# A change to a kernel

A Trainium2 kernel in Tile. Each change is traced through the code before it is run; then its result is given, and at the end why.

## The inputs

From the reference program:

~~~python
D_MODEL = 1024
BATCH = 1
SEQ = 256
DEPTH = 2
CHUNK = 64
Q_BLOCK = 128
ROPE_BASE = 10000.0
LN_EPS = 1e-5
NEG = -1e30
RET_HEADS = 4
RET_DIM = 64
RET_W = RET_HEADS * RET_DIM
MLA_HEADS = 8
MLA_NOPE = 64
MLA_ROPE = 32
MLA_V = 64
MLA_Q_RANK = 256
MLA_KV_RANK = 128
MLA_W = MLA_HEADS * MLA_V
MLSTM_HEADS = 4
MLSTM_DIM = 64
MLSTM_W = MLSTM_HEADS * MLSTM_DIM
MLSTM_CONV = 4
MIX_W = RET_W + MLA_W + MLSTM_W
IN_SIZES = (RET_W, RET_W, RET_W, RET_W, MLA_Q_RANK, MLA_KV_RANK, MLA_ROPE, MLSTM_W, MLSTM_W, MLSTM_W, MLSTM_W, MLSTM_HEADS, MLSTM_HEADS)
IN_IS_VALUE = (False, False, True, False, False, False, False, False, False, True, False, False, False)
D_IN = sum(IN_SIZES)
D_FF = 2816
N_EXPERTS = 8
TOP_K = 2
D_FF_EXPERT = 3584
N_DENSE = (DEPTH + 1) // 2
N_MOE = DEPTH // 2
DN_ALPHA = (2 * DEPTH) ** 0.25
DN_BETA = (8 * DEPTH) ** -0.25
kernel_name = 'hybrid_retention_mla_mlstm_moe_block'
~~~

The reference program's inputs, by name, type and shape:

~~~text
x: float32 [1, 256, 1024]
w_in: float32 [2, 1024, 2472]
ret_gn_w: float32 [2, 256]
mla_q_norm_w: float32 [2, 256]
mla_w_uq: float32 [2, 256, 768]
mla_kv_norm_w: float32 [2, 128]
mla_w_ukv: float32 [2, 128, 1024]
mlstm_conv_w: float32 [2, 4, 512]
mlstm_conv_b: float32 [2, 512]
mlstm_b_i: float32 [2, 4]
mlstm_b_f: float32 [2, 4]
mlstm_gn_w: float32 [2, 256]
w_out: float32 [2, 1024, 1024]
ln1_w: float32 [2, 1024]
ln1_b: float32 [2, 1024]
ffn_w_gate: float32 [1, 1024, 2816]
ffn_w_up: float32 [1, 1024, 2816]
ffn_w_down: float32 [1, 2816, 1024]
moe_router: float32 [1, 1024, 8]
moe_w_gate: float32 [1, 8, 1024, 3584]
moe_w_up: float32 [1, 8, 1024, 3584]
moe_w_down: float32 [1, 8, 3584, 1024]
ln2_w: float32 [2, 1024]
ln2_b: float32 [2, 1024]
~~~

## The kernel

This version passes the check below. Parts that the changes do not touch are left out, as marked.

~~~python
import math
from contextlib import ExitStack
import numpy as np
import concourse.bass as bass
import concourse.tile as tile
from concourse import mybir
from concourse.bass import ds
from concourse._compat import with_exitstack
F32 = mybir.dt.float32
F32R = mybir.dt.float32r
BF16 = mybir.dt.bfloat16
I32 = mybir.dt.int32
AF = mybir.ActivationFunctionType
OP = mybir.AluOpType
AX = mybir.AxisListType
P = 128
S = 256
D = 1024
KT = D // P
# ... lines 20 to 31 left out
MHL, MHM = 6, 4
# ... lines 33 to 38 left out
BEHF = 1
FINE = 8
BEHR = 0
KEEP = {2, 4, 6, 7, 8, 10, 11, 12, 13, 14, 19, 25, 26, 27, 29, 31, 33, 36, 38, 40, 44, 46, 54, 56, 59, 61, 63, 64, 67, 69, 74, 75, 78, 84, 85, 86, 87, 88, 90, 97, 101, 103, 106, 108, 110, 112, 113, 115, 116, 117, 119, 122, 123, 124, 125, 129, 131, 132, 135, 137, 139, 142, 144, 146, 147, 149, 150, 152, 157, 159, 162, 165, 169, 171, 173, 175, 177, 178, 179, 182, 183, 185, 187}
BEHL = ((0, 0), (0, 1), (1, 0))
WR = (20, 55, 90)
XPOOL = ((0, 0), (0, 1), (1, 1))
RSH = (0, 1)
RXS = (1,)
CF = 0
WF = 0
WM = 5
WARM_NS = 60
W0 = 25
W00 = 60
LT = 1
LX = 11
W1 = 0
FDN = 7
WHERE = [None] * 4 + ["e1r"] * 5 + ["wp"] * (MHL - MHM) + ["eb"] * NEB
ONCE = ["xg0", "xg1", "xp"]
XG = ["xg%d" % i for i in (0, 2, 0, 2, 1, 3, 1, 3)]
CAP = 128
HALF = CAP // 2
GAPS = 32, 160, 160
SGM, HTB, OHB = 2, 1, 1
NS = D_FE // 512
ORDER = [(0, 4), (1, 5), (2, 6), (3, 7)]
UNITS = [(e, s) for pair in ORDER for s in range(NS) for e in pair]
LATS = [{
        "ln": 25450, "conv": 10850, "lf": 4300, "scan": 1800, "soft": 5750, "copy": 1150, "dw": 3950, "cw": 150,
        "norm": 7150, "cell": 14450, "center": 7150, "turned": 400, "top": 3550, "latent": 6600, "gif": 400,
        "latent_free": 10500, "turn_free": 1000, "c": 650, "ur_free": 1700, "pcl_free": 0, "u": 50,
        "conv_free": 5800, "mqk": 8650, "v_free": 1050, "v": 1700, "up_free": 0, "qk": 2950, "vm_free": 100,
        "vm": 250, "pt_free": 1250, "att_free": 4750, "att": 0, "cell_free": 650, "rot_free": 850, "rqk": 3700,
        "rv_free": 0, "rv": 1200, "ret_free": 14450, "ln_skip": 300, "p_latent": 0, "p_conv": 11, "p_rot": 9,
        "p_out": 9, "p_proj": 12, "p_gates": 2, "p_up": 2, "p_att": 10, "p_cell": 2, "p_cell_out": 8, "p_ret": 2,
        "p_ret_out": 9},
    {
        "ln": 106150, "conv": 2250, "lf": 3800, "scan": 12000, "soft": 4500, "copy": 1750, "dw": 2650, "cw": 5500,
        "norm": 7300, "cell": 22500, "center": 3150, "turned": 1450, "top": 2300, "latent": 5950, "gif": 650,
        "latent_free": 10400, "turn_free": 500, "c": 1450, "ur_free": 450, "pcl_free": 0, "u": 0,
        "conv_free": 6950, "mqk": 300, "v_free": 450, "v": 1400, "up_free": 2750, "qk": 2600, "vm_free": 1100,
        "vm": 1600, "pt_free": 1000, "att_free": 3250, "att": 500, "cell_free": 1150, "rot_free": 300, "rqk": 4700,
        "rv_free": 0, "rv": 1200, "ret_free": 140450, "ln_skip": 2000, "p_latent": 5, "p_conv": 3, "p_rot": 6,
        "p_out": 2, "p_proj": 12, "p_gates": 5, "p_up": 7, "p_att": 1, "p_cell": 9, "p_cell_out": 4, "p_ret": 2,
        "p_ret_out": 0}]
def host_constants():
# ... lines 87 to 104 left out
    for h in range(RH):
        g = math.log(1.0 - 2.0 ** (-5.0 - h))
        d = np.where(diff >= 0, np.exp(np.maximum(diff, 0) * g) * 0.125, 0.0).astype(f32)
        dec.append(d)
# ... lines 109 to 125 left out
    for k in KEPT + EARLY + [k for k in c if k not in KEPT + EARLY + LATE] + LATE:
        off[k] = (o, c[k].shape[1])
        o += c[k].shape[1]
        cols.append(c[k].astype(f32))
# ... lines 130 to 143 left out
        self.time = None
    def fire(self, drv, dt):
        self.time = drv.t + dt
class Driver:
# ... lines 148 to 158 left out
    def add(self, prio, gen):
        self.n += 1
        self.chains.append([prio, self.n, gen, W(), self.t])
    def free(self, dt):
        self.released.append(self.t + dt)
    def ready(self, c):
        w = c[3]
        r = c[4] + w.dt
        for e in w.ev:
            if e.time is None:
# ... lines 169 to 177 left out
    def run(self):
        while self.chains:
            when = [(self.ready(c), c) for c in self.chains]
            now = [c for r, c in when if r <= self.t]
            if not now:
                self.t = min(r for r, _ in when)
# ... lines 184 to 189 left out
            try:
                c[3] = next(c[2])
# ... lines 192 to 194 left out
class Feed:
    def __init__(self):
        self.pieces, self.there, self.places, self.ahead = [], [], {}, AHEAD
        self.halves, self.done, self.behind, self.conv, self.free = [], 0, [], CONV, 0
    def add(self, *pieces, place=None):
        self.pieces += [(f, place) for f in pieces]
    def load(self, n):
        while n > 0 and self.pieces:
            f, place = self.pieces[0]
            if place is not None and place not in self.places:
                return
            self.pieces.pop(0)
            piece = Piece(self, f(*([self.places[place]] if place else [])))
            self.there.append(piece)
            n -= 1
    def next(self):
        self.load(self.ahead + 1 - len(self.there))
        return self.there.pop(0)
    def split(self, n):
        while self.done < min(n, len(self.halves)):
# ... lines 215 to 219 left out
class Piece:
    def __init__(self, feed, make):
        self.feed, self.make, self.out, self.n = feed, make, [None, None], len(feed.halves)
        feed.halves += [(self, 0), (self, 1)]
    def __getitem__(self, i):
        self.feed.split(self.n + i + 1 + self.feed.conv)
        return self.out[i]
@with_exitstack
def tile_hybrid_block(
    ctx: ExitStack, tc: tile.TileContext,
    x, x_t, w_in, mla_w_uq, mla_w_ukv, small, vecs, w_out, ln1_w, ln1_b, ffn_wg, ffn_wu, ffn_wd,
    router, moe_wg, moe_wu, moe_wd, ln2_w, ln2_b, cst, out, stop=None, dbg=None,
):
    nc = tc.nc
    pe, act, dve, pool, sp = nc.tensor, nc.scalar, nc.vector, nc.gpsimd, nc.sync
    def enter(*a, **k):
        return ctx.enter_context(tc.tile_pool(*a, **k))
    def gap(pl, n, tag):
        pl.tile([P, n // 4], F32, tag=tag, bufs=1, name=tag)
    ring = enter(name="ring", bufs=NRING)
    whl = enter(name="whl", bufs=MHL)
    bigp = enter(name="bigp", bufs=4)
# ... lines 242 to 245 left out
    def big(shape, dtype=F32R):
        return bigp.tile([P] + shape, dtype, tag="big", name="big")
# ... lines 248 to 257 left out
    def piece(src, a, b, by_col=False, pair=None, raw=None, cut=None, fine=False):
# ... lines 259 to 268 left out
        elif cut is None:
            sp.dma_start(wv, src)
        else:
            sp.dma_start(wv[:, :a // 2], src[:, :a // 2])
            cut.append(lambda: sp.dma_start(wv[:, a // 2:], src[:, a // 2:]))
        def half(i):
# ... lines 275 to 281 left out
            with ExitStack() as st:
                for i_ in feed.behind if feed.done > feed.free else ():
                    st.enter_context(tc.issue_after(i_))
                if feed.done - 1 in KEEP:
                    st.enter_context(tc.issue_after(next(j for j in reversed(nc.cur_bb.bb.instructions) if j.engine == dve.engine)))
                for c in ([(slice(None), j) for j in range(a_)] if a_ > 1 else [(slice(None), slice(None), slice(j * 512, j * 512 + 512)) for j in range(2)]) if fine else [slice(None)]:
                    act.copy(hv[c], src_[c])
# ... lines 289 to 294 left out
    def next_pair(moe=False):
        if moe and len(pairs) > MHM:
            routes["spare"] = ["wp%d" % i for i in pairs[MHM:]]
            del pairs[MHM:]
        pairs.append(pairs.pop(0))
# ... lines 300 to 304 left out
    feed = Feed()
    cuts = []
    def mm3(ps, s, m, first, last):
        pe.matmul(ps, s[0], m[0], start=first, stop=False)
        pe.matmul(ps, s[0], m[1], start=False, stop=False)
        pe.matmul(ps, s[1], m[0], start=False, stop=last)
    def mm3r(ps, s, m, first, last):
        pe.matmul(ps, s[0], m[0], start=first, stop=False)
        pe.matmul(ps, s[1], m[0], start=False, stop=False)
        pe.matmul(ps, s[0], m[1], start=False, stop=last)
    def split_from_psum(hi, lo, ps):
        act.copy(hi, ps)
        dve.tensor_tensor(lo, ps, hi.bitcast(F32), op=OP.subtract)
    def warm(n, of=None):
        pz = bank()
        of = ident.bitcast(BF16) if of is None else of
        for _ in range(n):
# ... lines 322 to 325 left out
    def transposed_x(xT, t):
        for half in range(2):
            pt = bank()
            for j in range(4):
                k = half * 4 + j
                pe.transpose(pt[:, j * P:(j + 1) * P], x_sb[:, t, k * P:(k + 1) * P], ident)
            v = pt.rearrange("p (j n) -> p j n", j=4)
            split_from_psum(xT[0][:, half * 4:half * 4 + 4, t * P:(t + 1) * P],
                            xT[1][:, half * 4:half * 4 + 4, t * P:(t + 1) * P], v)
    def rstd_of(mp, dst, var, n, more=None):
        v = mp.tile([P, n], F32, tag="rs_v", bufs=3, name="rs_v")
        t_ = mp.tile([P, n], F32, tag="rs_t", bufs=3, name="rs_t")
        if more is None:
# ... lines 339 to 343 left out
        for _ in range(3):
# ... lines 345 to 371 left out
    def norm_shift(t, rs, lb, src=None, done=None):
        src = x_sb[:, t] if src is None else src
# ... lines 374 to 378 left out
    def bcast_row(mp, src, n, tag, bufs=1):
# ... lines 380 to 383 left out
    def new_xT(part):
        xTs[part] = [big([KT, S]) for _ in range(2)]
        return xTs[part]
    def turn_x(part):
        def f(t):
            if t == 0:
                new_xT(part)
            transposed_x(xTs[part], t)
        return f
    def mixer_weights(l):
# ... lines 394 to 397 left out
        def by_channel(c0):
            return [lambda: piece(win[:, :, c0:c0 + 256], KT, 256)]
        feed.add(*by_token(0, 424, cuts if l == 0 else None), *by_channel(424), *by_channel(680), *by_token(936, 512), *by_channel(1448),
                 *by_channel(1704), *by_token(1960, 512))
        feed.add(*[lambda k0=k0: piece(wo[:, k0:k0 + 2], 2, D, pair=pair_in_one) for k0 in (2, 4)])
        feed.add(*[lambda k0=k0: piece(wo[:, k0:k0 + 2], 2, D) for k0 in (6, 0)])
# ... lines 404 to 412 left out
    def mixer(l, mq, ml, tabs, then):
        LAT = LATS[l]
        drv = Driver()
        early = ExitStack()
        mp = early.enter_context(phase("m%da" % l))
# ... lines 418 to 420 left out
        qT, kT = [big([MH, S], F32)[:96] for _ in range(2)]
# ... lines 422 to 428 left out
        def m3(ps, s, m, first, last):
            mm(ps, s[0], m[0], first, False)
            mm(ps, s[0], m[1], False, False)
            mm(ps, s[1], m[0], False, last)
        def m3r(ps, s, m, first, last):
            mm(ps, s[0], m[0], first, False)
            mm(ps, s[1], m[0], False, False)
            mm(ps, s[0], m[1], False, last)
        def take(name="pm"):
            drv.taken += 1
            return bank(name)
# ... lines 440 to 476 left out
        if l == 0:
            xv2 = x_t.rearrange("(k p) n -> p k n", p=P)
            xr = ring.tile([P, PIECE], F32, tag="w", name="xr").rearrange("p (k n) -> p k n", k=KT)
            for j in range(4):
                hs_ = slice(2 * j, 2 * j + 2)
                sp.dma_start(xr[:, hs_], xv2[:, hs_])
                act.copy(xT[0][:, hs_], xr[:, hs_])
                dve.tensor_tensor(xT[1][:, hs_], xr[:, hs_], xT[0][:, hs_].bitcast(F32), op=OP.subtract)
                if j % 2 == 0:
                    feed.load(1)
                else:
                    cuts.pop()()
# ... lines 489 to 492 left out
        if l == 0:
            feed.load(1)
            cme, pc, rows = mixer_tables(0, mp, ml)
            sp.dma_start(ck, cst[:, :_NKEPT])
        for n in range(2):
            feed.load(1)
# ... lines 499 to 506 left out
        def next_piece():
            used[0] += 1
            for f in hooks.pop(used[0], []):
                f()
            return feed.next()
        def token_group(n, together, done):
            yield W(banks=2)
            outs = [take() for _ in range(2)]
            pcs = []
            order = [(t, k) for k in range(KT) for t in range(2)] if together else [(t, k) for t in range(2) for k in range(KT)]
            for t, k in order:
                if k // 4 >= len(pcs):
                    pcs.append(next_piece())
# ... lines 520 to 524 left out
                m3(outs[t][:, :n], xs(k, t), (p_[0][:, k % 2], p_[1][:, k % 2]), k == 0, k == KT - 1)
                if k == KT - 1:
                    done(t, outs[t])
                yield W()
        def channel_group(done):
            yield W(banks=1)
            pcs = next_piece()
            ps = take()
            for k in range(KT):
                for j in range(2):
                    p_ = pcs[k // 4]
                    m3r(ps[:, j * S:(j + 1) * S], [q[:, k % 4, j * P:(j + 1) * P] for q in p_],
                        (xT[0][:, k], xT[1][:, k]), k == 0 and j == 0, k == KT - 1 and j == 1)
                if k == KT - 1:
# ... lines 539 to 545 left out
        def latent(t, ps):
# ... lines 547 to 550 left out
            act.activation(sq, ps[:, :256], AF.Square, scale=1.0 / 16, accum_out=ss[:, 0:1])
            act.activation(sq[:, :128], ps[:, 256:384], AF.Square, scale=128 ** -0.5, accum_out=ss[:, 1:2])
            rs = ml.tile([P, 2], F32, tag="ssr", bufs=2, name="ssr")
            rstd_of(ml, rs, ss, 2)
            if (l, t) in BEHL:
                feed.behind = [nc.cur_bb.bb.instructions[-1]]
# ... lines 557 to 572 left out
            pt = take()
            for j in range(4):
                tr(pt[:, j * P:(j + 1) * P], cn[:, j * P:(j + 1) * P], ident)
            tsl = slice(t * P, (t + 1) * P)
            for j in range(2):
                act.mul(cqT[:, j, tsl], pt[:, j * P:(j + 1) * P], pc[:, 20 + j:21 + j])
            act.mul(ckT[:, tsl], pt[:, 256:384], pc[:, 22:23])
            dve.tensor_copy(kT[64:, :, tsl], pt[64:96, None, 384:512].to_broadcast([32, MH, P]))
# ... lines 581 to 585 left out
        def gates():
# ... lines 587 to 590 left out
            act.activation(lf, lf, AF.Exp, scale=-1.0)
# ... lines 592 to 594 left out
            pu = take()
            mm(pu[:4, :S], lf[:, 0], ntri, True, False)
            mm(pu[:4, P:S], lf[:, 1], ntri[:, :P], False, False)
            mm(pu[:4, :P], gif[:, 0, 0], ident, False, False)
            mm(pu[:4, P:S], gif[:, 1, 0], ident, False, True)
            ur = ml.tile([4, S], F32, tag="t1", bufs=T1, name="ur")
            mr = ml.tile([4, S], F32, tag="t1", bufs=T1, name="mr")
            dve.tensor_copy(ur, pu[:4, :S])
            dve.tensor_copy(nselr, C("nsel"))
            dve.tensor_tensor_scan(mr, ur, ur, -3.0e38, op0=OP.max, op1=OP.max)
            act.copy(mrs[:4, :S], mr)
            dve.tensor_tensor(mrs[32:36, :S], mr, mrs[:4, :S].bitcast(F32), op=OP.subtract)
            act.copy(mrs[:4, S:], mrs[:4, P:S].bitcast(F32))
            act.copy(mrs[32:36, S:], mrs[32:36, P:S].bitcast(F32))
            drv.free(LAT["ur_free"])
            yield W(dt=LAT["scan"], banks=1)
            pcl = take()
# ... lines 612 to 620 left out
            pv = pcl[:, :16].rearrange("p (t g h) -> p t g h", t=2, g=2)
            dve.tensor_copy(uc, pv[:, :, 0])
            act.activation(emt, pv[:, :, 1], AF.Exp)
# ... lines 624 to 627 left out
        def conv_done(g):
            def done(ps):
                drv.add(LAT["p_conv"], conv(g, ps))
            return done
        def conv(g, ps):
            y = mp.tile([P, 2, S], F32, tag="t2", bufs=T2, name="y")
            th = mp.tile([P, 2, S], F32, tag="t2", bufs=T2, name="th")
            for j in range(2):
                c = 2 * g + j
                src = ps[:, j * S:(j + 1) * S]
                act.activation(y[:, j], src, AF.Identity, scale=pc[:, 12 + c:13 + c], bias=pc[:, 16 + c:17 + c])
# ... lines 639 to 645 left out
            yield W(dt=LAT["conv"])
            act.activation(th, y, AF.Tanh, scale=0.5)
# ... lines 648 to 656 left out
        def cell_values_done(t, ps):
            act.copy(vaug[:, t, :, :64], ps[:, :256].rearrange("p (h e) -> p h e", h=4))
            act.activation(og[:, t], ps[:, 256:], AF.Tanh, scale=0.5)
# ... lines 660 to 663 left out
        def up():
            yield W(ev=ev_c, banks=2)
            prs = []
            for j in range(2):
                pr = take()
# ... lines 669 to 671 left out
                act.copy(raw, pr[:, :S])
                prs.append((pr, raw))
                yield W()
            for j in range(2):
                yield W(banks=1)
                pn = take()
# ... lines 678 to 681 left out
                for r in range(2):
                    act.copy(qT[:64, 4 * j + r:4 * j + r + 3:2], pn[64 * r:64 * r + 64].rearrange("p (i n) -> p i n", i=2))
                drv.free(LAT["up_free"])
                yield W(banks=1)
                pk = take()
# ... lines 687 to 701 left out
            for t in range(2):
                yield W(banks=1)
                pvm = take()
                mm(pvm, ckT[:, t * P:(t + 1) * P], ukv[:, 512:], True, True)
                act.copy(vm[:, t], pvm)
# ... lines 707 to 709 left out
        ev_att = [Ev() for _ in range(6)]
        scale = 96 ** -0.5
        units = [(0, 0), (0, 1), (1, 0), (1, 1), (1, 2), (1, 3)]
        def attention():
            while units:
                t, g = units.pop(0)
# ... lines 716 to 719 left out
                ps = take()
# ... lines 721 to 727 left out
                dve.tensor_scalar(mx[:, :nh], mx[:, :nh], -scale, None, op0=OP.mult)
# ... lines 729 to 731 left out
                for i in range(nh):
                    act.activation(prv[:, i], pv3[:, i], AF.Exp, scale=scale, bias=mx[:, i:i + 1], accum_out=sm[:, i:i + 1])
# ... lines 734 to 740 left out
                act.copy(pT, ps)
                yield W(dt=LAT["copy"], ev=[ev_vm])
# ... lines 743 to 750 left out
                split_from_psum(aT[0][:, k0:k0 + n2, t * P:(t + 1) * P], aT[1][:, k0:k0 + n2, t * P:(t + 1) * P],
# ... lines 752 to 757 left out
        def merged(src, dst, t, ev):
            pt = take()
            for j in range(2):
                tr(pt[:, j * P:(j + 1) * P], src[:, j * P:(j + 1) * P], ident)
            if t == 0:
                dst["all"] = mq.tile([P, 2, 2, 2, P], F32R, tag=dst["tag"], name="mT")
            dst[t] = [dst["all"][:, t, i] for i in range(2)]
            split_from_psum(dst[t][0], dst[t][1], pt[:, :256].rearrange("p (j n) -> p j n", j=2))
            drv.free(LAT["att_free"])
            ev.fire(drv, LAT["att"])
        def norm(src, wgts, dst, evs, lat):
# ... lines 769 to 777 left out
            for t in range(2):
# ... lines 779 to 784 left out
                os_.append(of)
# ... lines 786 to 791 left out
        ev_dw = [Ev() for _ in range(4)]
        def cell():
            while heads:
                h = heads.pop(0)
                j = h // 2
                yield W(banks=1, ev=[ev_u])
                ps = take()
# ... lines 799 to 815 left out
        def cell_out():
            yield W(banks=2, ev=ev_dw + [ev_v])
            pss = [take() for _ in range(2)]
# ... lines 819 to 831 left out
            for _ in range(2):
# ... lines 833 to 843 left out
        def rotation(g, ps):
            raw = mp.tile([P, 2, S], F32, tag="t2", bufs=T2, name="rraw")
            act.copy(raw, ps.rearrange("p (j n) -> p j n", j=2))
            yield W(dt=LAT["copy"])
# ... lines 848 to 859 left out
        def retention_values_done(t, ps):
            act.copy(rv[:, t], ps[:, :256])
            act.activation(rg[:, t], ps[:, 256:], AF.Tanh, scale=0.5)
# ... lines 863 to 868 left out
        ev_ar = [Ev() for _ in range(4)]
        def retain():
            while rheads:
                h = rheads.pop(0)
                yield W(banks=1, ev=ev_rqk)
                ps = take()
# ... lines 875 to 884 left out
        def retain_out():
            yield W(banks=1, ev=ev_ar + [ev_rv])
            ps = take()
            pv = ps.rearrange("p (t h e) -> p t h e", t=2, h=4)
            for h in range(4):
                hs = slice(h * 64, (h + 1) * 64)
                weigh(lambda t: pv[:, t, h], ars[h], rv[:, 0, hs], rv[:, 1, hs])
            drv.free(LAT["ret_free"])
            ev_ret[0].fire(drv, 0)
            yield from norm(lambda t, h: pv[:, t, h], [rg[:, 0], rg[:, 1]], rT, ev_rT, LAT["norm"])
# ... lines 895 to 905 left out
        def output(t):
            if t == 0:
                for k0 in range(2):
                    lwb.append(bcast_row(mq, (ln1_w, ln1_b)[k0][l], D, "m4", 2))
            yield W(banks=2)
            pmix = [take("pmix") for _ in range(2)]
# ... lines 912 to 915 left out
            for n in range(4):
# ... lines 917 to 925 left out
                if len(wo_pcs) <= n:
                    wo_pcs.append(next_piece())
# ... lines 928 to 944 left out
            if t == 1:
                feed.split_more(AT_END)
            residual_norm(mq, t, pmix, *lwb)
            if t == 1 and BEH:
                feed.behind = [nc.cur_bb.bb.instructions[-1]]
# ... lines 950 to 953 left out
        def end_early():
            yield W(ev=ev_att + ev_cell + ev_ret)
            early.close()
            if l == 1:
                m1s.close()
                feed.places["e1r"] = e1r.enter_context(phase("e1r"))
                feed.load(len(WHERE) + len(ONCE) - len(feed.there))
# ... lines 961 to 965 left out
        for _ in range(3):
            drv.add(LAT["p_att"], attention())
        for _ in range(2):
# ... lines 969 to 976 left out
    def ffn_weights():
# ... lines 978 to 980 left out
        for f2 in range(D_FF // 256):
            for w in (wg, wu):
                feed.add(lambda w=w, f2=f2: piece(w[:, :, f2 * 256:(f2 + 1) * 256], KT, 256, by_col=f2 > 0))
            feed.add(lambda pl, f2=f2: piece(wd[:, 2 * f2:2 * f2 + 2], 2, D, pair=pair_of(pl, FDN)), place="f0")
    def ffn(mp, then):
# ... lines 986 to 992 left out
        def down(t, hT, pw):
            for h in range(2):
                if seen[t] == 0:
                    acc[t][h] = bank("acc")
                mm3(acc[t][h], [q[:, t * P:(t + 1) * P] for q in hT],
                    [q[:, 0, h * 512:(h + 1) * 512] for q in pw], seen[t] == 0, seen[t] == nf - 1)
            seen[t] += 1
        def split(dst, src):
            act.copy(dst[0], src)
# ... lines 1002 to 1005 left out
        hTs = [new_h() for _ in range(2)]
        feed.conv = CF
        pg, pu, pdn = feed.next(), feed.next(), feed.next()
        sgs = []
        for t in range(2):
            if t == 1:
                warm(WF)
                transposed_x(xT, t)
                if BEHF:
                    feed.behind = [nc.cur_bb.bb.instructions[-1]]
                feed.conv = CONV
            ps = bank()
            for j, pw in enumerate((pg, pu)):
                for k in range(KT):
                    mm3(ps[:, j * S:(j + 1) * S], [q[:, k, t * P:(t + 1) * P] for q in xT],
                        [q[:, k % 4] for q in pw[k // 4]], k == 0, k == KT - 1)
            sg = mp.tile([P, S], F32, tag="sg", bufs=3, name="sg")
            act.activation(sg, ps[:, :S], AF.Silu)
            dve.tensor_tensor(sg, sg, ps[:, S:], op=OP.mult)
            sgs.append(sg)
        todo = []
        for f2 in range(1, nf // 2):
            if f2 == 3:
                bias = bias_logits(mp)
            if f2 in (3, 6):
                next(bias)
            prev = pdn
            pg, pu, pdn = feed.next(), feed.next(), feed.next()
            for i in range(2):
                ft = 2 * f2 + i
                ps = bank()
                for j, pw in enumerate((pg, pu)):
                    for k in range(KT):
                        mm3r(ps[:, j * S:(j + 1) * S], [q[:, k] for q in pw[i]],
                             (xT[0][:, k], xT[1][:, k]), k == 0, k == KT - 1)
                sg = mp.tile([P, S], F32, tag="sg", bufs=3, name="sg")
                hT = new_h()
                act.activation(sg, ps[:, :S], AF.Silu)
                dve.tensor_tensor(sg, sg, ps[:, S:], op=OP.mult)
                split(hT, sg)
                if ft == 2:
                    for t in range(2):
                        pt = bank()
                        for n in range(2):
                            pe.transpose(pt[:, n * P:(n + 1) * P], sgs[t][:, n * P:(n + 1) * P], ident)
                        for n in range(2):
                            split([q[:, t * P:(t + 1) * P] for q in hTs[n]], pt[:, n * P:(n + 1) * P])
                    todo += [(0, 0, hTs[0], prev[0]), (1, 0, hTs[0], prev[0]), (0, 1, hTs[1], prev[1]), (1, 1, hTs[1], prev[1])]
                else:
                    late = []
                    for d in todo:
                        if d[0] == 1 and d[1] >= nf - HOLD:
                            late.append(d)
                        else:
                            down(d[0], *d[2:])
                    todo = late
                todo += [(t, ft, hT, pdn[i]) for t in range(2)]
        feed.load(feed.ahead)
        for t in range(2):
            for d in todo:
                if d[0] == t:
                    down(t, *d[2:])
# ... lines 1068 to 1070 left out
    def moe_weights():
# ... lines 1072 to 1078 left out
        def add(src, a, b):
            where = place()
            fine = count[0] > 6 * len(UNITS) - FINE
            if where in ONCE:
                feed.add(lambda pl: piece(src, a, b, raw=(pl, "x" if where == "xp" else XG[ORDER[1][int(where[2])]]), pair=of_moe, fine=fine), place=where)
            elif where == "wp":
                spare[0] += 1
                feed.add(lambda pl, i=spare[0] % (MHL - MHM): piece(src, a, b, raw=(pl, routes["spare"][i]), pair=of_moe, fine=fine), place=where)
            elif where:
                feed.add(lambda pl: piece(src, a, b, raw="big" if where == "eb" else (pl, WHERE.count(where)), pair=of_moe, fine=fine), place=where)
            else:
                feed.add(lambda: piece(src, a, b, pair=of_moe, fine=fine))
# ... lines 1091 to 1096 left out
        def quarters(w):
# ... lines 1098 to 1103 left out
            def half(h):
                hv, lv = [q.rearrange("p (k n) -> p k n", k=2) for q in next_pair(True)]
                for k in range(2):
                    act.copy(hv[:, k], tv[:, k, h])
# ... lines 1108 to 1112 left out
        prev = None
        for e, s_ in UNITS:
            whole(wg[e], s_)
            whole(wu[e], s_)
            if prev:
                rows_(wd[prev[0]], prev[1])
            prev = (e, s_)
        add(wd[prev[0]][:, -4:-2], 2, D)
        feed.add(lambda: quarters(wd[prev[0]]))
# ... lines 1122 to 1125 left out
    slots = small_tile(4 * NE, "slots").rearrange("p (t e i) -> p t e i", t=2, i=2)
    slot = slots[:, :, :, 0]
    lgs = [(small_tile(NE, "lg%d" % t), small_tile(NE, "m8%d" % t)) for t in range(2)]
    routes = {}
    def split_x(t):
        xh, xl = routes["x"]
        for h in range(2):
            c = slice(h * 512, (h + 1) * 512)
            act.copy(xh[:, t, c], x_sb[:, t, c])
            (pool if (t, h) in XPOOL else dve).tensor_tensor(xl[:, t, c], x_sb[:, t, c], xh[:, t, c].bitcast(F32), op=OP.subtract)
    brow, crow = small_tile(NE, "brow"), small_tile(NE, "crow")
    def router_columns(pl):
        rt = pl.tile([P, KT, NE], F32, tag="rt", name="rt")
        act.dma_start(rt, router[0].rearrange("(k p) e -> p k e", p=P))
        return rt
    def route_tables(pl):
# ... lines 1142 to 1145 left out
        wcol = pl.tile([P, KT], F32, tag="wcol", name="wcol")
        act.dma_start(wcol, small[1][:, 31:])
        pool.tensor_tensor(rt, rt, wcol[:, :, None].to_broadcast([P, KT, NE]), op=OP.mult)
        routes["rt"], routes["tri"], routes["pool"] = rt, tri, pl
    def bias_logits(pl):
        cols = pl.tile([P, 2, KT], F32, tag="cols", name="cols")
        rt = router_columns(pl)
        shares = pl.tile([P, 2, NE, KT], F32, tag="shares", name="shares")
# ... lines 1154 to 1157 left out
        for a in range(2):
            pool.tensor_tensor(shares[:, a], rt.rearrange("p k e -> p e k"), cols[:, a, None].to_broadcast([P, NE, KT]), op=OP.mult)
# ... lines 1160 to 1163 left out
        act.copy(brow, pb[:, :NE])
        act.mul(crow, pb[:, NE:2 * NE], -1.0)
        yield
    def route(mp, t, mv, lw, lb):
        if t == 0:
            routes["xf"] = big([2, KT, P], F32)
            routes["x"] = [big([2, D]) for _ in range(2)]
            routes["pcm"] = bank()
        xf, pcm, rt, tri = routes["xf"][:, t], routes["pcm"], routes["rt"], routes["tri"]
        for half in range(2):
            pt = bank()
            for j in range(4):
                k = half * 4 + j
                pe.transpose(pt[:, j * P:(j + 1) * P], x_sb[:, t, k * P:(k + 1) * P], ident)
            act.copy(xf[:, half * 4:half * 4 + 4], pt.rearrange("p (j n) -> p j n", j=4))
# ... lines 1179 to 1182 left out
        for k in range(KT):
            pe.matmul(pl[:, :NE], xf[:, k], rt[:, k], start=(k == 0), stop=(k == KT - 1))
# ... lines 1185 to 1188 left out
        with tc.issue_after(nc.cur_bb.bb.instructions[-1]) if t in RSH else ExitStack():
# ... lines 1190 to 1205 left out
        if t == 1:
            again = routes["pool"].tile([P, NE], F32, tag="again", name="again")
            dve.tensor_scalar(again, pcm[:, 2 * NE:3 * NE], float(HALF), float(HALF), op0=OP.is_le, op1=OP.mult)
            dve.tensor_tensor(slots[:, :, :, 1], slot, again[:, None, :].to_broadcast([P, 2, NE]), op=OP.add)
            routes["last"] = nc.cur_bb.bb.instructions[-1]
            for t in range(2):
                with tc.issue_after(routes["sel"]) if t in RXS else ExitStack():
                    split_x(t)
    def moe(mp, free_order):
        nonlocal x_sb
        fold = mp.tile([P, HALF], F32R, tag="fold", name="fold")
# ... lines 1217 to 1219 left out
        feed.load(len(WHERE) + len(ONCE) - len(feed.there))
        def gather_places(two):
            return ([mp.tile([P, KT, 2, P], F32R, tag=XG[e], name="xg") for e in two],
                    mp.tile([P, 2, 2, P], F32R, tag="oh", bufs=OHB, name="oh"))
        first_places = gather_places(ORDER[0])
# ... lines 1225 to 1227 left out
        act.copy(fold, ident[:, HALF:])
        many = {}
        def load_counts(*es):
            for e in es:
                many[e] = nc.values_load(counts[:, e:e + 1], engines=[mybir.EngineType.PE], min_val=0, max_val=S)
# ... lines 1233 to 1236 left out
                gs = mp.tile([P, 1], F32, tag="gs", bufs=2, name="gs")
                dve.tensor_scalar(nm, m8[:, 0:1], -1.0, None, op0=OP.mult)
                act.activation(lg, lg, AF.Exp, bias=nm)
                dve.scalar_tensor_tensor(gate[:, t], lg, 1.0, sel[:, t], op0=OP.mult, op1=OP.mult, accum_out=gs)
                dve.reciprocal(gs, gs)
                dve.tensor_scalar(gate[:, t], gate[:, t], gs, None, op0=OP.mult)
        def fullest():
            mxr = mp.tile([2 * NE, 1], F32, tag="mxr", name="mxr")
            mxf = mp.tile([1, 1], F32, tag="mxf", name="mxf")
            cnt = mp.tile([1, NE], F32, tag="cnt", name="cnt")
            pmx = bank()
            pe.transpose(pmx[:2 * NE, :P], sf, ident)
            dve.tensor_reduce(mxr, pmx[:2 * NE, :P], axis=AX.X, op=OP.max)
            yield
            pe.transpose(pmx[:1, :2 * NE], mxr, ident[:2 * NE, :2 * NE])
            dve.tensor_reduce(mxf, pmx[:1, :2 * NE], axis=AX.X, op=OP.max)
            dve.tensor_copy(full, mxf)
            dve.tensor_reduce(cnt, pmx[:1, :2 * NE].rearrange("p (t e) -> p e t", t=2), axis=AX.X, op=OP.max)
            dve.tensor_copy(counts, cnt)
# ... lines 1256 to 1261 stand in the diff
                dve.tensor_tensor(oh[:, t].rearrange("p i (j s) -> p i j s", j=2),
                                  iota.rearrange("p (j s) -> p j s", j=2)[:, None].to_broadcast([P, 2, 2, HALF]),
                                  slots[:, t, two[0]:two[1] + 1:two[1] - two[0]][:, :, :, None].to_broadcast([P, 2, 2, HALF]), op=OP.is_equal)
            for i, e in enumerate(two):
                state[e] = [xg[i], None, None]
            yield
            for k in range(KT):
                ps = bank()
                for part, src in enumerate((xh, xl)):
                    for t in range(2):
# ... lines 1272 to 1279 stand in the diff
                ohT = mp.tile([P, S], F32R, tag="ohT", bufs=3, name="ohT")
                gsl = mp.tile([P, 1], F32, tag="gsl", bufs=3, name="gsl")
                for t in range(2):
# ... lines 1283 to 1290 stand in the diff
                yield
        z = {}
        hs = {}
        gapped = []
        tasks = []
        def little():
            while tasks:
                try:
                    next(tasks[0])
                    return
                except StopIteration:
                    tasks.pop(0)
        def products(e, todo):
            def plain():
                for ps, st, m, first, last in todo:
                    mm3(ps, (st[:, 0], st[:, 1]), m, first, last)
            if e not in many:
                plain()
                return
            with tc.If(many[e] > HALF) as cmp:
                plain()
            with cmp.Else():
                for part in range(2):
                    for ps, st, m, first, last in todo:
# ... lines 1315 to 1321 stand in the diff
                if k % 4 == 0:
# ... lines 1323 to 1346 stand in the diff
            with tc.If(many[e] > HALF) as cmp:
                for j in range(4):
                    pe.transpose(pt[:, j * P:(j + 1) * P], hs[e, s][:, j * P:(j + 1) * P], ident)
            with cmp.Else():
                for j in range(4):
                    for i in range(2):
                        c = j * P + i * HALF
                        pe.transpose(pt[:, c:c + HALF], hs[e, s][:HALF, j * P:(j + 1) * P], ident[:HALF, :HALF])
            if last:
                hT = mp.tile([P, 4, 2, P], F32R, tag=XG[5], name="hl")
            else:
                if not gapped:
                    gap(mp, GAPS[1], "gap1")
# ... lines 1360 to 1368 stand in the diff
            for j in range(2):
                pw = feed.next()
                last = (e, s, j) == (*UNITS[-1], 1)
                for i in range(2):
                    products(e, [(z[e][h], hT[:, 2 * j + k],
# ... lines 1374 to 1381 stand in the diff
            zb = mp.tile([P, 2, 2, 512], F32R, tag=XG[e], name="zb")
            def scale(h):
                zh, zl = zb[:, h, 0], zb[:, h, 1]
                act.mul(zh, zz[h], gsl)
                dve.scalar_tensor_tensor(zl, zz[h], gsl, zh.bitcast(F32), op0=OP.mult, op1=OP.subtract)
            def back(t, h, whole=None):
                ps = bank()
                if whole is None:
                    for part in range(2):
                        pe.matmul(ps, ohT[:, t * P:(t + 1) * P], zb[:, h, part], start=(part == 0), stop=(part == 1))
                else:
                    pe.matmul(ps, ohT[:, t * P:(t + 1) * P].bitcast(F32), whole, start=True, stop=True)
                ys = x_sb[:, t, h * 512:(h + 1) * 512]
                if sums is None:
                    dve.tensor_tensor(ys, ys, ps, op=OP.add)
                else:
# ... lines 1398 to 1405 stand in the diff
                    yield
            else:
                scale(0)
                zf = mp.tile([P, 512], F32, tag="sgm", bufs=SGM, name="zf")
                act.mul(zf, zz[1], gsl)
                for t in range(2):
                    back(t, 0)
                for t in range(2):
                    back(t, 1, zf)
        if BEHR is not None:
            feed.behind, feed.free = [routes["last"]], feed.done + BEHR
        first = gather(ORDER[0])
        for _ in range(KT + 1):
            next(first)
        gates()
# ... lines 1421 to 1445 stand in the diff
                    pool.tensor_tensor(x_sb[:, t], xh[:, t].bitcast(F32), xl[:, t].bitcast(F32), op=OP.add)
                    pool.tensor_scalar(x_sb[:, t], x_sb[:, t], ALPHA, None, op0=OP.mult)
            if s == 3 and e == ORDER[i_][0] and i_ + 1 < len(ORDER):
                tasks.append(gather(ORDER[i_ + 1]))
            if s > 1:
                little()
            prev = (e, s)
        lwb = big([PIECE], F32)
        lw, lb = lwb[:, :D], lwb[:, D:]
        for v, dst in ((ln2_w, lw), (ln2_b, lb)):
# ... lines 1456 to 1465 stand in the diff
            for e in range(NE):
                oh = mp.tile([P, 2, P], F32, tag="oh", bufs=OHB, name="oh2")
                for t in range(2):
                    dve.tensor_scalar(oh[:, t], iota, float(CAP), slot[:, t, e:e + 1], op0=OP.add, op1=OP.is_equal)
                xg = mp.tile([P, KT, P], F32, tag="xg0", name="xg2")
                for k in range(KT):
                    ps = bank()
                    n = 0
                    for src in (xh, xl):
                        for t in range(2):
                            pe.matmul(ps[:, :P], src[:, t, k * P:(k + 1) * P].bitcast(F32), oh[:, t], start=(n == 0), stop=(n == 3))
                            n += 1
                    act.copy(xg[:, k], ps[:, :P])
                z2_ = mp.tile([P, 2, 512], F32, tag="xg2", name="z2")
                z2 = [z2_[:, h] for h in range(2)]
                for h in range(2):
                    dve.memset(z2[h], 0.0)
                with tc.For_i(0, D_FE, P) as f0:
                    wg_ = ring.tile([P, PIECE], F32, tag="w", name="wgx")
                    wu_ = ring.tile([P, PIECE], F32, tag="w", name="wux")
                    wd_ = ring.tile([P, PIECE], F32, tag="w", name="wdx")
                    wgv = wg_[:, :D].rearrange("p (k f) -> p k f", k=KT)
                    wuv = wu_[:, :D].rearrange("p (k f) -> p k f", k=KT)
# ... lines 1489 to 1492 left out
                    for j, wv in enumerate((wgv, wuv)):
                        for k in range(KT):
                            pe.matmul(ps[:, j * P:(j + 1) * P], wv[:, k], xg[:, k], start=(k == 0), stop=(k == KT - 1))
                    hT = mp.tile([P, 512], F32, tag="sgm", bufs=SGM, name="hT2")[:, :P]
                    act.activation(hT, ps[:, :P], AF.Silu)
                    dve.tensor_tensor(hT, hT, ps[:, P:2 * P], op=OP.mult)
                    for h in range(2):
                        po = bank()
                        pe.matmul(po, hT, wd_[:, h * 512:(h + 1) * 512], start=True, stop=True)
                        dve.tensor_tensor(z2[h], z2[h], po, op=OP.add)
                pt = bank()
                ohT = mp.tile([P, S], F32, tag="ohT", bufs=3, name="ohT2")
                gsl = mp.tile([P, 1], F32, tag="gsl", bufs=3, name="gsl2")
                for t in range(2):
                    pe.transpose(pt[:, t * P:(t + 1) * P], oh[:, t], ident)
                for t in range(2):
                    pe.matmul(pt[:, S:S + 1], oh[:, t], gate[:, t, e:e + 1], start=(t == 0), stop=(t == 1))
                act.copy(ohT, pt[:, :S])
                dve.tensor_copy(gsl, pt[:, S:S + 1])
                for h in range(2):
                    dve.tensor_scalar(z2[h], z2[h], gsl, None, op0=OP.mult)
                    for t in range(2):
                        ps = bank()
                        pe.matmul(ps, ohT[:, t * P:(t + 1) * P], z2[h], start=True, stop=True)
# ... lines 1517 to 1522 left out
        var = [mp.tile([P, 2], F32, tag="lnvar", bufs=2, name="lnvar") for _ in range(2)]
        for t in range(2):
# ... lines 1525 to 1527 left out
            for h in range(2):
                act.activation(bank(), x_sb[:, t, h * 512:(h + 1) * 512], AF.Square, bias=mean[:, 0:1], scale=D ** -0.5, accum_out=var[t][:, h:h + 1])
# ... lines 1530 to 1536 left out
    def phase(name, side="left"):
        return tc.tile_pool(name=name, bufs=1, side=side, reuse_waits="tile")
    act.preload_act_table_set("exp_and_others")
    order = ctx.enter_context(ExitStack())
    order.enter_context(tc.manual_schedule(engines={mybir.EngineType.PE}))
# ... lines 1542 to 1548 left out
    e1r, m1s = ExitStack(), ExitStack()
    with phase("m1r", "right") as mr:
        tabs = mixer_tables(1, m1s.enter_context(phase("m1s")), mr)
        with phase("f0") as mp:
            feed.places["f0"] = mp
            ffn(mp, turn_x("m1"))
        dump("x1", x_sb)
        ctx.enter_context(e1r)
# ... lines 1557 to 1559 left out
    with phase("e1", "right") as mp:
        feed.places["e1"] = feed.places["eb"] = feed.places["xg0"] = feed.places["xg1"] = mp
        feed.places["wp"], feed.places["xp"] = whl, xpool
        moe(mp, order.close)
def host_layout(a):
# ... lines 1565 to 1568 left out
    d["w_in"] = np.concatenate([w[:, :, i:j] for _, i, j in cut], -1)
# ... lines 1570 to 1573 left out
    per_channel = [a["mlstm_conv_w"].reshape(DEPTH, 16, P), a["mlstm_conv_b"].reshape(DEPTH, 4, P),
                   a["mla_q_norm_w"].reshape(DEPTH, 2, P), a["mla_kv_norm_w"].reshape(DEPTH, 1, P), a["ln1_b"].reshape(DEPTH, KT, P), a["ln1_w"].reshape(DEPTH, KT, P)]
# ... lines 1576 to 1583 left out
def kernel(**inputs):
# ... lines 1585 to 1589 left out
    for name, a in host_layout({n: np.asarray(v) for n, v in inputs.items()}).items():
        arrays[f"in_{name}_dram"] = a
        args.append(nc.dram_tensor(f"in_{name}_dram", a.shape, mybir.dt.from_np(a.dtype), kind="ExternalInput").ap())
    for i, (shape, dtype) in enumerate(_OUTS):
        dt = mybir.dt.from_np(np.dtype(dtype))
        args.append(nc.dram_tensor(f"out_{i}_dram", shape, dt, kind="ExternalOutput").ap())
# ... lines 1596 to 1599 left out
~~~

## The check

Each version is built for the chip and then run in the instruction-level simulator with its race detector on. The run must end, and the outputs must be finite and agree with the reference within bounds. A version can fail by a data race, a semaphore race, a deadlock, NaN or inf, wrong values, a read of memory that it has not written, or a refusal by the build. The simulator fills memory that was never written with NaN and refuses most reads of bytes that still belong to an earlier tile. Tile gives a tile its slot at its first write; tiles of one tag take their slots in the order in which the code first writes them, while other ready work may be reordered; a deadlock over slots is found when the kernel is built.

## Change 1, to the kernel above

~~~diff
--- before.py
+++ after.py
@@ -1256,6 +1256,18 @@
             yield
             load_counts(*ORDER[0])
         state = {}
+        waiting = None
+        def soon(f):
+            if waiting is None:
+                f()
+            else:
+                waiting.append(f)
+        def soon_one():
+            if waiting:
+                waiting.pop(0)()
+        def soon_all():
+            while waiting:
+                waiting.pop(0)()
         def gather(two):
             xg, oh = first_places if two == ORDER[0] else gather_places(two)
             for t in range(2):
@@ -1272,8 +1284,10 @@
                         pe.matmul(ps[:, part * S:(part + 1) * S], src[:, t, k * P:(k + 1) * P],
                                   oh[:, t].rearrange("p i s -> p (i s)"), start=(t == 0), stop=(t == 1))
                 pv = ps.rearrange("p (a i s) -> p a i s", a=2, i=2)
-                act.copy(xg[0][:, k], pv[:, :, 0])
-                dve.tensor_copy(xg[1][:, k], pv[:, :, 1])
+                def take(k=k, pv=pv):
+                    act.copy(xg[0][:, k], pv[:, :, 0])
+                    dve.tensor_copy(xg[1][:, k], pv[:, :, 1])
+                soon(take)
                 yield
             for i, e in enumerate(two):
                 pt = bank()
@@ -1283,8 +1297,10 @@
                     pe.transpose(pt[:, t * P:(t + 1) * P], oh[:, t, i].bitcast(F32), ident)
                 for t in range(2):
                     pe.matmul(pt[:, S:S + 1], oh[:, t, i].bitcast(F32), gate[:, t, e:e + 1], start=(t == 0), stop=(t == 1))
-                act.copy(ohT, pt[:, :S])
-                dve.tensor_copy(gsl, pt[:, S:S + 1])
+                def take(pt=pt, ohT=ohT, gsl=gsl):
+                    act.copy(ohT, pt[:, :S])
+                    dve.tensor_copy(gsl, pt[:, S:S + 1])
+                soon(take)
                 state[e][1:] = [ohT, gsl]
                 if two != ORDER[0]:
                     load_counts(e)
@@ -1315,7 +1331,7 @@
                         both = st.rearrange("p a s -> p (a s)")[:, HALF:HALF + P]
                         pe.matmul(ps, both, m[part], start=first and part == 0,
                                   stop=last and part == 1)
-        def half_mm(e, after=None):
+        def half_mm(e, after={}):
             xg = state[e][0]
             ps = bank()
             for k in range(0, KT, 2):
@@ -1323,24 +1339,25 @@
                     pcs = feed.next()
                 m = pcs[k % 4 // 2]
                 products(e, [(ps, xg[:, k + i], [q[:, i] for q in m], k + i == 0, k + i == KT - 1) for i in range(2)])
-                if k == 2 and after:
-                    after()
-            if e not in many:
-                return ps, None
-            low = mp.tile([P, 512], F32R, tag="sgm", bufs=SGM, name="low")
-            act.copy(low[HALF:], ps[HALF:])
-            return ps, low
+                soon_one()
+                after.get(k // 2, lambda: None)()
+            return ps, [] if e in many else None
+        def lower(ps, low):
+            if low is not None:
+                low.append(mp.tile([P, 512], F32R, tag="sgm", bufs=SGM, name="low"))
+                act.copy(low[0][HALF:], ps[HALF:])
         def folded(e, ps, low):
             if low is not None:
+                low, = low
                 with tc.If(many[e] <= HALF) as cmp:
                     pe.matmul(ps[:HALF], fold[HALF:], low[HALF:], start=False, stop=True, skip_group_check=True)
                 with cmp.Else():
                     pe.matmul(ps[:HALF, :8], fold[:HALF], fold[:HALF, :8], start=False, stop=True, skip_group_check=True)
-        def hidden(e, s, pg, pu):
-            sg = mp.tile([P, 512], F32, tag="sgm", bufs=SGM, name="sgm")
-            act.activation(sg, pg, AF.Silu)
-            dve.tensor_tensor(sg, sg, pu, op=OP.mult)
-            hs[e, s] = sg
+        def hidden(e, s, pg):
+            hs[e, s] = mp.tile([P, 512], F32, tag="sgm", bufs=SGM, name="sgm")
+            act.activation(hs[e, s], pg, AF.Silu)
+        def hidden_times(e, s, pu):
+            dve.tensor_tensor(hs[e, s], hs[e, s], pu, op=OP.mult)
         def turn(e, s):
             last = (e, s) == UNITS[-1]
             pt = bank()
@@ -1360,9 +1377,9 @@
                 hT = mp.tile([P, 4, 2, P], F32R, tag="hT", bufs=HTB, name="hT")
                 if not gapped:
                     gapped.append(gap(mp, GAPS[2], "gap2"))
-            split_from_psum(hT[:, :, 0], hT[:, :, 1], pt.rearrange("p (j s) -> p j s", j=4))
             hs[e, s] = hT
-        def down(e, s, between=None):
+            return lambda: split_from_psum(hT[:, :, 0], hT[:, :, 1], pt.rearrange("p (j s) -> p j s", j=4))
+        def down(e, s, after={}):
             if s == 0:
                 z[e] = [bank("z") for _ in range(2)]
             hT = hs.pop((e, s))
@@ -1374,8 +1391,8 @@
                                   [q[:, k] for q in pw[h]] if last else [q[:, 0, h * 512:(h + 1) * 512] for q in pw[k]],
                                   s == 0 and j == k == 0, s == NS - 1 and j == k == 1)
                                  for k, h in ([(0, i), (1, i)] if last else [(i, 0), (i, 1)])])
-                if between and j == 0:
-                    between()
+                    soon_one()
+                    after.get(2 * j + i, lambda: None)()
         def scatter(e, sums=None):
             _, ohT, gsl = state.pop(e)
             zz = z.pop(e)
@@ -1398,8 +1415,9 @@
                     dve.scalar_tensor_tensor(ys, ys, 1.0, ps, op0=OP.mult, op1=OP.add, accum_out=sums[t][:, h:h + 1])
             if sums is None:
                 for h in range(2):
-                    scale(h)
+                    soon(lambda h=h: scale(h))
                 yield
+                soon_all()
                 for t in range(2):
                     for h in range(2):
                         back(t, h)
@@ -1421,25 +1439,35 @@
         tasks.append(fullest())
         tasks.append(first)
         prev = None
+        waiting = []
+        inner = ExitStack()
+        inner.enter_context(tc.manual_schedule(engines={mybir.EngineType.Activation, mybir.EngineType.DVE}))
+        feed.conv = MHM - 1
         for i_, (e, s) in [(i // (2 * NS), u) for i, u in enumerate(UNITS)]:
+            if s == 0:
+                soon_all()
+            end = (e, s) == UNITS[-1]
             pg, low_g = half_mm(e)
             little()
+            split_hidden = turn(*prev) if prev else lambda: None
+            pu, low_u = half_mm(e, {0: split_hidden, 1: lambda: lower(pg, low_g), 3: lambda: folded(e, pg, low_g)})
+            little()
             if prev:
-                turn(*prev)
-            pu, low_u = half_mm(e, lambda: folded(e, pg, low_g))
-            little()
-            def finish():
-                folded(e, pu, low_u)
-                hidden(e, s, pg, pu)
-                if (e, s) == UNITS[-1]:
-                    turn(e, s)
-            if prev:
-                down(*prev, finish)
+                def product():
+                    folded(e, pu, low_u)
+                    hidden(e, s, pg)
+                    if end:
+                        hidden_times(e, s, pu)
+                down(*prev, {0: lambda: lower(pu, low_u), 1 if end else 2: product,
+                             3: (lambda: turn(e, s)()) if end else lambda: hidden_times(e, s, pu)})
                 if prev[1] == NS - 1:
                     tasks.append(scatter(prev[0]))
                     little()
             else:
-                finish()
+                lower(pu, low_u)
+                folded(e, pu, low_u)
+                hidden(e, s, pg)
+                hidden_times(e, s, pu)
             if (e, s) == (0, 2):
                 x_sb = xpool.tile([P, 2, D], F32, tag="x", name="x_sb")
                 for t in range(2):
@@ -1456,10 +1484,12 @@
             sp.dma_start(dst, bass.AP(tensor=v.tensor, offset=v[1].offset, ap=[[0, P], [1, D]]))
         while tasks:
             little()
+        soon_all()
         down(*prev)
         sums = [mp.tile([P, 2], F32, tag="sums", bufs=2, name="sums") for _ in range(2)]
         for _ in scatter(prev[0], sums):
             pass
+        inner.close()
         free_order()
         v = nc.values_load(full, min_val=0, max_val=S)
         with tc.If(v > CAP):
~~~

### Trace

**Step 1. The hunks, in order.**
- Hunk 1 adds `waiting`, `soon`, `soon_one` and `soon_all`, a queue of deferred closures.
- Hunks 2 and 3 defer the PSUM evacuations of `gather`: writes to `xg` (tags `xg0` to `xg3`) and to `ohT` and `gsl` (tags with `bufs=3`), with the bank held meanwhile.
- Hunk 4 makes `half_mm` call `soon_one()` and a callback after each of its four product groups. The `low` tile (tag `sgm`, `SGM` = 2) moves to `lower`.
- Hunk 5 splits `hidden` into `hidden` and `hidden_times`. `turn` returns its PSUM split as a closure that writes `hT` (`HTB` = 1).
- Hunk 6 gives `down` the same callbacks, and hunk 7 defers `scale` in `scatter`.
- Hunk 8 opens `tc.manual_schedule` for Activation and DVE, sets `feed.conv = MHM - 1` = 3, and reorders the unit loop.
- Hunk 9 adds `soon_all()` before the last `down`, and `inner.close()`.

**Step 2. Are the closures and names bound when they run?**
`take(k=k, pv=pv)` and `take(pt=pt, ohT=ohT, gsl=gsl)` bind by default arguments, and `scale` gets `h=h`. `waiting` is None during the nine initial `next(first)` calls, so those evacuations run at once; later it is a list. `product` and the lambdas run inside the iteration that made them. `down(*prev)` at the end uses the `{}` default. Nothing is read under an unbound name.

**Step 3. Does conversion three halves ahead overwrite a weight pair still in use?**
With four pairs, `self.feed.split(self.n + i + 1 + self.feed.conv)` at half m converts through half m+3, which takes the pair of half m-1. `half_mm` reads half 0, runs its products, and then reads half 1. `down` reads `pw[k]` with k = i, or `pw[h]` with h = i in the last piece. The matmuls on half m-1 are thus earlier in program order, and the copy waits on them.

**Step 4. Does `sgm` with two slots survive fixed orders?**
The first writes in a middle unit are `low` for pg, `low` for pu, then `hs`. Call the slots A and B. `low_g` takes A, and PE reads it in `folded` at callback 3. `low_u` takes B, once the older `hs` or `low` there has been read. `hs` takes A after that `folded`. The next `low_g` takes B after `folded(e, pu, low_u)`, and the next `low_u` takes A after `turn` has read `hs`. Every release stands earlier in the code than the write that needs it. In the last unit `product` runs at 1 and `turn(e, s)()` at 3, after `hidden_times`, so the values are ready.

**Step 5. Banks and `hT`.**
A middle unit holds four z banks, pg, one gather bank, the `turn` bank and pu, which is eight. `soon_one()` after the first pu product frees the gather bank, and `split_hidden` then frees the `turn` bank. The definition of `bank` is left out, so its tags cannot be confirmed. `hT` with one slot is rewritten in the second `half_mm`, after the previous unit's `down` has read it.

**Step 6. Does `ohT` with three slots survive an in-order Activation queue?**
When do its fourth write and its first release stand in the code? `NS` = 3584/512 = 7, so the first pair's units run (0,0), (4,0), ..., (0,6), (4,6).

`ohT` for experts 0 and 4 comes from the rest of `first`, in the early `little()` calls. They are read only by `back`, in `scatter(0)` and `scatter(4)`, so they stay live until then.

`tasks.append(gather(ORDER[i_ + 1]))` runs when `s == 3 and e == ORDER[i_][0]`, so at unit (0,3). That generator takes one step for `oh`, eight for k, and one each for experts 1 and 5: eleven steps. A unit with s > 1 in which no `scatter` is appended has three `little()` calls: after pg, after pu, and at its end.

- End of (0,3): step 1.
- (4,3): steps 2 to 4.
- (0,4): steps 5 to 7.
- (4,4): steps 8 to 10. Step 10 builds `ohT` for expert 1, the third live tile.
- (0,5): the first `little()` is step 11, which builds `ohT` for expert 5, the fourth.

If `fullest` or the rest of `first` still sat in the queue at (0,3), the count would shift. From (0,0) to (0,3) there are fourteen or more calls, against two remaining steps of `first` and the few yields of `fullest`; part of that body is outside the print, but the printed part is short. The release lies six units of calls after step 1 in any case, so a small shift changes nothing.

**Step 7. Where does the fourth write land, and what must precede its slot?**
Step 11 queues `take`, and `soon_one()` runs it in the second `half_mm` of (0,5), after the k = 0 group. So `act.copy(ohT, pt[:, :S])` takes its place on Activation there, before `split_hidden` of that unit, before every later `lower`, `hidden` and weight conversion.

Its slot comes free only when one of the tiles of experts 0, 4 and 1 is finished. The earliest is expert 0's. Its last reads are the matmuls `pe.matmul(ps, ohT[:, t * P:(t + 1) * P], zb[:, h, part], ...)` in `scatter(0)`. `scatter(0)` is appended after `down(0, 6)`, in unit (4,6), three units later. Those matmuls need `zb` from `act.mul(zh, zz[h], gsl)`, and `zz` from `down(0, 6)`, which needs `hT` from `act.copy` through `split_from_psum` in units (0,5) onward. All of these are Activation instructions behind the blocked copy.

**Step 8. Can the order give way?**
`inner.enter_context(tc.manual_schedule(engines={mybir.EngineType.Activation, mybir.EngineType.DVE}))` covers the whole loop, so Activation keeps the order of the code. The Trainium skill's PSUM page says ScalarE and VectorE queues are strict FIFO, so the chip offers no reordering either. Before the change these engines were not under the manual schedule, so the copy could be placed after `scatter(0)` with `pt` merely held; the diff removes that freedom. `gsl`, also `bufs=3`, closes the same cycle on DVE: its fourth write waits for `scale` of expert 0, whose `dve.scalar_tensor_tensor` stands behind it.

**Step 9. The other places.**
`scatter(0)` would take its second step at the end of (4,6), where `soon_all()` precedes the `back` matmuls, so `zb` is written before it is read. `soon_all()` at `s == 0` completes `xg` before its first product. The final `soon_all()` empties the queue. No unordered access or illegal operand shows there.

**Step 10. Weighing.**
One fault stands: Activation's copy into the fourth `ohT` waits for a tile whose last reader needs later Activation work. It does not depend on timing or data, and it would be met when slots are assigned. The forecast is a deadlock found at build.

Verdict before the run: it deadlocks (chance of passing: 7 in 100).

### Result

The version deadlocked.

~~~text
DeadlockException: Deadlock detected!
Tile ohT_7107 (needed by I-7155, InstTensorCopy from kernel.py::1301) is waiting for a slot of tag 'ohT' (without tag= or offset=, a tile's tag is its name) of pool 'e1' (bufs=3); all of that tag's slots are held by ohT_5107, ohT_5192, ohT_7027.
Tile w_7519 (needed by I-7520, InstDMACopy from kernel.py::270) is waiting for a slot of tag 'w' (without tag= or offset=, a tile's tag is its name) of pool 'e1r' (bufs=5); all of that tag's slots are held by w_7044, w_7076, w_7420, w_7452, w_7489.
Tile w_7599 (needed by I-7600, InstDMACopy from kernel.py::270) is waiting for a slot of tag 'wp1' of pool 'whl' (bufs=1); all of that tag's slots are held by w_7139.
Tile w_7632 (needed by I-7633, InstDMACopy from kernel.py::270) is waiting for a slot of tag 'wp0' of pool 'whl' (bufs=1); all of that tag's slots are held by w_7175.
Tile big_7664 (needed by I-7665, InstDMACopy from kernel.py::270) is waiting for a slot of tag 'big' (without tag= or offset=, a tile's tag is its name) of pool 'bigp' (bufs=4); all of that tag's slots are held by big_4610, big_4611, big_7208, big_7240.
Tile w_7731 (needed by I-7732, InstDMACopy from kernel.py::270) is waiting for a slot of tag 'w' (without tag= or offset=, a tile's tag is its name) of pool 'ring' (bufs=4); all of that tag's slots are held by w_7277, w_7307, w_7353, w_7387.
If the tiles on a line above must be live at the same time, raise bufs= for their tag or give some of them another tag.
  line 1626, in kernel: with _tile.TileContext(nc) as tc:
~~~

## Trying a fix

Steps 6 to 8 found this fault: `ohT_7107` is the fourth tile, for expert 5, its `take` is line 1301, and `ohT_5107`, `ohT_5192`, `ohT_7027` are those of experts 0, 4 and 1. Its build must follow `scatter(0)`; a fourth slot would need unproven space.

~~~diff
--- before.py
+++ after.py
@@ -1258,4 +1258,5 @@
         state = {}
         waiting = None
+        later = []
         def soon(f):
             if waiting is None:
@@ -1290,5 +1291,5 @@
                 soon(take)
                 yield
-            for i, e in enumerate(two):
+            def turned(i, e):
                 pt = bank()
                 ohT = mp.tile([P, S], F32R, tag="ohT", bufs=3, name="ohT")
@@ -1303,7 +1304,13 @@
                 soon(take)
                 state[e][1:] = [ohT, gsl]
+                yield
+            for i, e in enumerate(two):
                 if two != ORDER[0]:
                     load_counts(e)
-                yield
+                if i and two != ORDER[0]:
+                    later.append(turned(i, e))
+                    yield
+                else:
+                    yield from turned(i, e)
         z = {}
         hs = {}
@@ -1463,4 +1470,6 @@
                 if prev[1] == NS - 1:
                     tasks.append(scatter(prev[0]))
+                    tasks.extend(later)
+                    later.clear()
                     little()
             else:
~~~

Expert 5's `ohT` and `gsl` are now built in unit (1,0), after both `back` steps of `scatter(0)`, in a `little()` call that was idle; live tiles stay at three, and experts 6 and 7 follow the same pattern. `oh` stays live until then, before the next gather at (1,3). No space is added. The risk is a second cycle among weights, banks or `sgm` that the first one hid. Chance of passing: 72 in 100.

The patched version passed the check.

The run confirms the cause and the count: with expert 5's `ohT` and `gsl` built after `scatter(0)`, three slots suffice and no hidden second cycle shows, though the patched version was not run on a chip. The patch cures the fault. It gives up only the early place of those builds for experts 5, 6 and 7. The deferred evacuations and the manual schedule stay. No other printed place needs mending.

## Why change 1 failed

The deciding rule comes from the code and the text of the check: a slot is given at a first write, `ohT` has `bufs=3`, and `tc.manual_schedule` holds Activation and DVE to code order, so a first write there cannot wait for a release that rests on a later instruction of the same engine. Before the change the same tiles and `bufs=3` passed, because Activation could place that copy after later work.

On a chip. The build stops while the instructions are being ordered, so no program exists and nothing reaches a chip.

The trace in hindsight. The forecast was right, and steps 6 to 8 decided it. Two details prove false, and neither touches the forecast. Step 6 says that part of `fullest` is outside the print, but its last lines stand at the top of the diff's first hunk, and it has two yields; with the two steps left of `first`, the queue is empty by the fifth `little()`, well before (0,3), so the count holds. Step 1 numbers nine hunks where the diff has ten, so most of its labels from hunk 4 on are too low by one. Step 5 rested on the left-out `bank`; the message lists no bank wait, and the patched version passed. The second cycle of step 8, on `gsl`, is not listed in the message and was not run alone; the patched version lacks it, because expert 5's `gsl` is built together with its `ohT`, after `scatter(0)`.

To carry over. When a change puts an engine under `tc.manual_schedule`, count for each tag with fixed `bufs` the live tiles at every first write on that engine, and check that the release each write needs rests on no later instruction of the same engine.
